# A change to a kernel

A Trainium2 kernel in raw Bass. Each change is traced through the code before it is run; then its result is given, and at the end why.

## The inputs

From the reference program:

~~~python
D_MODEL = 2048
BATCH = 1
SEQ = 512
DEPTH = 1
S5_WIDTH = D_MODEL // 4
S5_GROUP = 16
S5_GROUPS = S5_WIDTH // S5_GROUP
S5_STATE = 64
S5_DT_MIN = 1e-3
S5_DT_MAX = 1e-1
POOL_WIDTH = D_MODEL // 4
POOL_WINDOWS = (2, 4, 8, 16)
POOL_NGROUPS = len(POOL_WINDOWS)
POOL_GROUP = POOL_WIDTH // POOL_NGROUPS
GLA_HEADS = 4
GLA_V_WIDTH = D_MODEL // 2
GLA_K_WIDTH = GLA_V_WIDTH // 2
GLA_DK = GLA_K_WIDTH // GLA_HEADS
GLA_DV = GLA_V_WIDTH // GLA_HEADS
GLA_GATE_RANK = 16
GLA_TAU = 16.0
GLA_CHUNK = 64
MIX_WIDTH = S5_WIDTH + POOL_WIDTH + GLA_V_WIDTH
IN_SPLITS = (S5_WIDTH, POOL_WIDTH, GLA_K_WIDTH, GLA_K_WIDTH, GLA_V_WIDTH, GLA_GATE_RANK, GLA_V_WIDTH)
IN_WIDTH = sum(IN_SPLITS)
D_FF = 5632
CONV_WIDTH = 3
PLE_DIM = 256
EPS = 1e-6
kernel_name = "hymba_s5_pool_gla_hybrid"
~~~

The reference program's inputs, by name, type and shape:

~~~text
x: float32 [1, 512, 2048]
p: float32 [1, 1, 512, 256]
norm_mix_w: float32 [1, 2048]
w_in: float32 [1, 2048, 4112]
s5_a_re: float32 [1, 32, 64]
s5_a_im: float32 [1, 32, 64]
s5_log_dt: float32 [1, 32]
s5_b_re: float32 [1, 32, 64, 16]
s5_b_im: float32 [1, 32, 64, 16]
s5_c_re: float32 [1, 32, 16, 64]
s5_c_im: float32 [1, 32, 16, 64]
s5_d: float32 [1, 512]
s5_w_glu: float32 [1, 512, 512]
s5_b_glu: float32 [1, 512]
pool_w: float32 [1, 4, 128, 128]
pool_scale: float32 [1, 512]
gla_w_a2: float32 [1, 16, 512]
gla_b_a: float32 [1, 512]
gla_norm_w: float32 [1, 256]
w_out: float32 [1, 2048, 2048]
norm_ffn_w: float32 [1, 2048]
w_up: float32 [1, 2048, 11264]
conv_w: float32 [1, 3, 5632]
conv_b: float32 [1, 5632]
w_down: float32 [1, 5632, 2048]
norm_ple_w: float32 [1, 2048]
w_ple: float32 [1, 256, 2048]
w_pg: float32 [1, 2048, 2048]
final_norm_w: float32 [2048]
~~~

## The kernel

This version passes the check below. Parts that the changes do not touch are left out, as marked.

~~~python
from contextlib import ExitStack, contextmanager
import math
import concourse.bass as bass
from concourse import mybir
P = 128
SEQ = 512
D = 2048
KT = D // P
D_FF = 5632
FT = D_FF // P
QUARTERS = 4
QT = FT // QUARTERS
PLE_KT = 2
# ... lines 14 to 17 left out
PAIRS = 16
STATES = 64
POOL_TILES = 4
HEADS = 4
CHUNK = 64
CHUNKS = SEQ // CHUNK
DV = 256
RANK = 16
N_U, N_Q, N_K, N_G, N_V, N_POOL, N_R = 0, 4, 8, 12, 13, 21, 25
IN_TILES = 33
OUT0 = IN_TILES
FFN0 = OUT0 + KT
UP = 2 * QT
PER_QUARTER = UP + KT
PLE0 = FFN0 + QUARTERS * PER_QUARTER
# ... lines 33 to 45 left out
TWO_PI = 2.0 * math.pi
INV_2PI = 1.0 / TWO_PI
PI2_A = 6.28125
PI2_B = round((TWO_PI - PI2_A) * 2 ** 20) / 2 ** 20
PI2_C = TWO_PI - PI2_A - PI2_B
TO_INT = 1.5 * 2.0 ** 23
TO_2_16 = 1.5 * 2.0 ** 7
SIN_SCALE = 6.283185
# ... lines 54 to 60 left out
        self.sem, self.at, self.n = sem, 0, 0
# ... lines 62 to 67 left out
def repeat(eng, times, **per):
    start = {k: c.at for k, (c, _) in per.items()}
    seen = {k: c.n for k, (c, _) in per.items()}
    with eng.Fori(0, times) as i:
        for k, (c, m) in per.items():
            c.at = start[k] + i * m
        yield i
    for k, (c, m) in per.items():
        assert c.n - seen[k] == m, (k, c.n - seen[k], m)
        c.at, c.n = start[k] + times * m, seen[k] + times * m
def build(nc, A):
    with ExitStack() as ctx:
        def sb(name, shape, dt=F32, where=ctx):
            return where.enter_context(nc.sbuf_tensor(name, shape, dt))
        def sem(name):
            return ctx.enter_context(nc.semaphore(name))
        xs_hi = sb("xs_hi", [P, KT, SEQ], F32R)
        xs_lo = sb("xs_lo", [P, KT, SEQ], F32R)
# ... lines 86 to 88 left out
        Y = sb("Y", [P, KT, SEQ])
# ... lines 90 to 94 left out
        def par(name, i=0, n=1):
            if isinstance(i, int):
                return params[:, PC[name] + i:PC[name] + i + n]
            return params[:, bass.ds(i + PC[name], n)]
        mix = ExitStack()
        QKV = sb("QKV", [P, KT, SEQ], where=mix)
# ... lines 101 to 107 left out
        CM = sb("CM", [P, 2, PAIRS, 32], where=s5)
        s5s = sb("s5s", [P, 17, PAIRS], where=s5)
# ... lines 110 to 125 left out
        mix.close()
        outp = ExitStack()
# ... lines 128 to 145 stand in the diff
        v_im = [Y[:, 14 + b, :] for b in range(2)]
        B_in = [QKV[:, 8 + c, :] for c in range(2)]
        B_bar = [QKV[:, 10 + c, :] for c in range(2)]
        B_prod = QKV[:, 12, :]
# ... lines 150 to 152 left out
        glu_gate = [Y[:, 9, :], Y[:, 10, :], Y[:, 11, :], Y[:, 15, :]]
        window = [Y[:, 12, :], Y[:, 13, :]]
# ... lines 155 to 161 stand in the diff
        sq_used = sem("sq_used")
        s5_in = sem("s5_in")
# ... lines 164 to 167 left out
        p_in = sem("p_in")
        w_in = [sem(f"w_landed{s}") for s in range(2)]
        hi_made = sem("hi_made")
        lo_made = sem("lo_made")
        tile_done = sem("tile_done")
        evacuated = sem("evacuated")
        xs_hi_made = sem("xs_hi_made")
        xs_lo_made = sem("xs_lo_made")
        ones_set = sem("ones_set")
        squared = sem("squared")
        sum_spread = sem("sum_spread")
        var_made = sem("var_made")
        root_made = sem("root_made")
# ... lines 181 to 187 stand in the diff
        cm_made = sem("cm_made")
        trig_made = sem("trig_made")
# ... lines 190 to 236 left out
        mid_lo_made = sem("mid_lo_made")
        p_hi_made = sem("p_hi_made")
        p_lo_made = sem("p_lo_made")
# ... lines 240 to 247 left out
        h_made = sem("h_made")
        step_turns = sem("step_turns")
        turns_made = sem("turns_made")
        diag_made = sem("diag_made")
# ... lines 252 to 254 left out
        lo_begun = sem("lo_begun")
        scaled = sem("scaled")
# ... lines 257 to 262 stand in the diff
        def landed(eng, c, e=0):
            eng.wait_ge(w_in[c % 2], (e + c // 2 + 1) * 16)
        def in_width(n):
            return W_G if n == N_G else W_FULL
        def in_bank(n):
            return n if n < 4 else n % 2
# ... lines 269 to 272 left out
        def _(sp):
# ... lines 274 to 277 left out
            for n in range(IN_TILES):
                src = A["w_in_g"] if n == N_G else A["w_in"][n - (n > N_G)]
# ... lines 280 to 297 left out
                if n == HEAD_SLOT + 2:
                    sp.wait_ge(states_made, PAIRS)
                    sp.dma_start(Y[:, 12:16, :], A["w_glu"]).then_inc(glu_in, 16)
                if n == HEAD_SLOT + 5:
                    sp.wait_ge(glu_done, 4)
                    sp.dma_start(w_pool, A["w_pool"]).then_inc(wpool_in, 16)
            for s in range(2):
                weights(OUT0 + s, 0, A["w_out"][s], W_FULL)
            sp.wait_ge(y_gla_made, 2 * HEADS)
            for g in range(4):
                sp.dma_start(x_res[:, 4 * g:4 * g + 4, :], A["x"][:, 4 * g:4 * g + 4, :]).then_inc(xres_in[g], 16)
            with sp.Fori(1, KT // 2) as i:
                for s in range(2):
                    weights(OUT0 + s, i, A["w_out"][2 * i + s], W_FULL)
            with sp.Fori(0, QUARTERS) as q:
                with sp.Fori(0, QT) as i:
                    for s in range(2):
                        weights(FFN0 + s, q * HALF_Q + i, A["w_up"][q * UP + 2 * i + s], W_FULL)
                with sp.Fori(0, KT // 2) as i:
                    for s in range(2):
# ... lines 318 to 324 stand in the diff
                for s in range(2):
                    weights(PG0 + s, i, A["w_pg"][2 * i + s], W_FULL)
            for t in range(KT):
                from_pool = t % 3 == 2 and t // 3 < POOL_OUT
                j = t // 3 if from_pool else POOL_OUT + t - min((t + 1) // 3, POOL_OUT)
                sp.wait_ge(*((out_pool_made, j + 1) if from_pool else (out_made, j + 1 - POOL_OUT)))
                sp.dma_start(A["out"][:, j, :], Y[:, j, :]).then_inc(written, 16)
            sp.wait_ge(written, 16 * KT)
        @block.tensor
        def _(pe):
            def product(out, w_h, w_l, x_h, x_l, first, last):
# ... lines 336 to 348 stand in the diff
                nc.tensor.matmul(out[:], ones[:], src, start=True, stop=True).then_inc(sum_spread, 1)
            def sum_tokens(n_squares, parts, out, done):
                if n_squares:
                    pe.wait_ge(sq_used, n_squares)
                for j in range(4):
                    for e, src in enumerate(parts):
                        m = nc.tensor.matmul(out[:, j:j + 1], src[:, j * P:(j + 1) * P], ones[:, 0:1],
                                             start=e == 0, stop=e == len(parts) - 1)
                m.then_inc(done, 1)
# ... lines 358 to 389 left out
            def glu(j):
                if j == 0:
                    pe.wait_ge(gelu_made, S5_TILES)
                    pe.wait_ge(glu_in, 16)
                if j == 1:
                    pe.wait_ge(logits_out, 1)
                if j == 2:
                    pe.wait_ge(sc_masked, 1)
                if j == 3:
                    pe.wait_ge(glu_sig, 3)
                for k in range(S5_TILES):
                    m = nc.tensor.matmul(bank[(6, 7, 5, 5)[j]][:], Y[:, 12 + k, j * P:(j + 1) * P], Y[:, k, :],
                                         start=k == 0, stop=k == S5_TILES - 1)
                m.then_inc(glu_done, 1)
# ... lines 404 to 460 left out
            def head_o(h):
# ... lines 462 to 464 left out
                for e in range(2):
                    es = slice(e * P, (e + 1) * P)
                    for j in range(4):
                        nc.tensor.matmul(bank[6 + e][:, j * P:(j + 1) * P], v_tok[:, j, es], sc[:, j, :],
                                         start=True, stop=False, skip_group_check=True)
                        for c in (2 * j, 2 * j + 1):
                            if c >= 1:
                                ts = slice(c * CHUNK, (c + 1) * CHUNK)
# ... lines 473 to 482 left out
            for n in range(IN_TILES):
                pe.wait_ge(*((lo_begun, 1) if n == 0 else (lo_made, n + 1)))
                if n >= 4:
                    pe.wait_ge(evacuated, n - 1)
                def before(k, n=n):
                    if n == 0:
# ... lines 489 to 498 stand in the diff
                            glu(3)
                        if n in (HEAD_SLOT + 5, HEAD_SLOT + 7):
                            mix_pool(n - HEAD_SLOT - 4)
                        if n in norm_slot:
                            head_norm(norm_slot.index(n))
                    if k == KT - 4 and n in norm_slot:
# ... lines 505 to 511 stand in the diff
                    read_states(n - READ_SLOT)
                if BU_SLOT <= n < BU_SLOT + PAIRS:
                    bu(n - BU_SLOT)
                s = n - HEAD_SLOT
                if s >= 3 and s % 2 == 1:
# ... lines 517 to 529 stand in the diff
                    mix_pool(s - 4)
            for n in (OUT0, OUT0 + 1):
                pe.wait_ge(lo_made, n + 1)
                pe.wait_ge(evacuated, n - 1)
                def before(k, n=n):
                    if n == OUT0:
                        pe.wait_ge(xs_lo_made, KT + k + 1)
                tile(n % 2, bank[n % 2][:], xs_hi, xs_lo, KT, before)
            with pe.Fori(1, KT // 2) as i:
# ... lines 539 to 563 stand in the diff
                slot = (PLE0 + s) % 2
# ... lines 565 to 574 left out
            with pe.Fori(0, KT // 2) as i:
                for s in range(2):
                    pe.wait_ge(lo_made, 2 * i + (PG0 + s + 1))
# ... lines 578 to 584 stand in the diff
            link_count = Count(a_link)
            def link(ins):
                act.wait_ge(a_link, link_count.inc(ins))
            def w_half(c, e=0, width=W_FULL, used=0):
                landed(act, c, e)
                act.wait_ge(tile_done, 2 * e + (c - 1 - used))
# ... lines 591 to 594 left out
            def x_half(k, gain=None):
                scale = 1.0 if gain is None else par(gain, k)
                nc.scalar.activation(xs_hi[:, k, :], Y[:, k, :], ACT.Identity, scale=scale).then_inc(xs_hi_made, 1)
            def square(src, used, made):
                act.wait_ge(evacuated, made)
                act.wait_ge(sq_used, used)
                nc.scalar.activation(sq[:], src, ACT.Square).then_inc(squared, 1)
# ... lines 602 to 650 left out
            def gate_glu(j):
                act.wait_ge(glu_done, j + 1)
                nc.scalar.activation(glu_gate[j], bank[(6, 7, 5, 5)[j]][:], ACT.Sigmoid,
                                     bias=par("b_glu", j)).then_inc(glu_sig, 1)
            def silu_r(k):
# ... lines 656 to 661 stand in the diff
                    x_half(k, "mix")
                if g == 0:
                    landed(act, 0)
                    for half in range(2):
                        hs = slice(half * D // 2, (half + 1) * D // 2)
# ... lines 667 to 684 stand in the diff
            nc.scalar.activation(rstd[:], bank[7][:], ACT.Copy).then_inc(rstd_made, 1)
            for n in range(2, IN_TILES):
# ... lines 687 to 715 left out
                if s in (5, 7, 9):
# ... lines 717 to 727 stand in the diff
                elif k < 8:
# ... lines 729 to 732 left out
            with act.Fori(0, KT // 2 - 1) as i:
                for s in range(2):
                    w_half(OUT0 + 2 + s, i)
# ... lines 736 to 745 stand in the diff
                e = q * HALF_Q + i
                f = q * QT + i
                w_half(FFN0 + 2, e, width)
                act.wait_ge(conv_made, f + 1)
                nc.scalar.activation(silu_g[:], conv_acc[:], ACT.Silu).then_inc(silu_made, 1)
                act.wait_ge(mid_made, f + 1)
# ... lines 752 to 758 stand in the diff
                with act.Fori(0, KT // 2 - 1) as i:
                    for s in range(2):
# ... lines 761 to 773 stand in the diff
                    landed(act, PG0)
                    act.wait_ge(ple_done, PLE_PER)
                    nc.scalar.activation(w_hi[PG0 % 2][:], w_raw[PG0 % 2][:], ACT.Copy).then_inc(hi_made, 1)
                act.wait_ge(ple_done, k + 1)
                nc.scalar.activation(ple[:, k, :], bank[3 + k % 4][:], ACT.Copy).then_inc(ple_out, 1)
            w_first(PG0 + 1)
            root(2, rstd[:], val[:])
            def gate(i, s, last):
# ... lines 782 to 788 left out
                src = Y[:, j, :] if isinstance(i, int) else Y[:, bass.ds(j, 1), :]
# ... lines 790 to 801 left out
        def _(dve):
            tt, ts, stt = nc.vector.tensor_tensor, nc.vector.tensor_scalar, nc.vector.scalar_tensor_tensor
            links = Count(v_link)
            def link(ins):
                dve.wait_ge(v_link, links.inc(ins))
            def w_rest(c, e=0, width=W_FULL):
                dve.wait_ge(hi_made, 2 * e + (c + 1))
                tt(w_lo[c % 2][:, 0:width], w_raw[c % 2][:, 0:width], w_hi[c % 2][:, 0:width].bitcast(F32),
                   ALU.subtract).then_inc(lo_made, 1)
            def x_rest(k, stage, gain=None):
                dve.wait_ge(xs_hi_made, stage * KT + k + 1)
                hi = xs_hi[:, k, :].bitcast(F32)
                if gain is None:
                    ins = tt(xs_lo[:, k, :], Y[:, k, :], hi, ALU.subtract)
                else:
                    ins = stt(xs_lo[:, k, :], Y[:, k, :], par(gain, k), hi, ALU.mult, ALU.subtract)
                ins.then_inc(xs_lo_made, 1)
            def add_square(n):
                dve.wait_ge(squared, n + 1)
                tt(ss[:], ss[:], sq[:], ALU.add).then_inc(sq_used, 1)
                dve.wait_ge(sq_used, n + 1)
# ... lines 823 to 828 left out
            def rms(n, spread, v):
                dve.wait_ge(sum_spread, n + 1)
                ts(v, spread[:], 1.0 / D, EPS, ALU.mult, ALU.add).then_inc(var_made, 1)
# ... lines 832 to 840 stand in the diff
                   y.unsqueeze(2).to_broadcast([P, 4, P]), ALU.mult).then_inc(diag, 1)
            def evacuate(n):
                dve.wait_ge(tile_done, n + 1)
                m = RANK if n == N_G else P
                if n < N_Q:
                    dst = Y[:, n, :]
                elif n < N_G:
                    dst = QKV[:, n - N_Q, :]
                elif n == N_G:
                    dst = g_lr[:]
                elif n < N_POOL:
                    dst = QKV[:, 8 + n - N_V, :]
                elif n < N_R:
                    dst = Y[:, 4 + n - N_POOL, :]
                else:
                    if n == N_R + 4:
                        dve.wait_ge(pooled, POOL_TILES)
                    if n == N_R + 6:
# ... lines 859 to 913 stand in the diff
                link(stt(turns[:], iota_t[:], col[1], turns[:], ALU.mult, ALU.subtract))
                link(stt(turns[:], iota_t[:], col[2], turns[:], ALU.mult, ALU.add))
                ts(turns[:], turns[:], 0.5, -0.5, ALU.min, ALU.max).then_inc(turns_made, 1)
            def rotate_scan(i):
# ... lines 918 to 923 stand in the diff
                tt(re, b_re, cos, ALU.mult)
# ... lines 925 to 973 left out
                ins.then_inc(S_made, 1)
# ... lines 975 to 980 stand in the diff
                    m = stt(o, o, par("gla_w", e), bank[2][:], ALU.mult, ALU.mult)
# ... lines 982 to 986 left out
            def scale_pool(g):
                dve.wait_ge(pool_mixed, g + 1)
# ... lines 989 to 994 stand in the diff
                if g == 0:
                    for half in range(2):
                        dve.wait_ge((hi_begun, hi_made)[half], 1)
                        hs = slice(half * D // 2, (half + 1) * D // 2)
                        tt(w_lo[0][:, hs], w_raw[0][:, hs], w_hi[0][:, hs].bitcast(F32),
                           ALU.subtract).then_inc((lo_begun, lo_made)[half], 1)
            w_rest(1)
            for k in range(KT):
                dve.wait_ge(squared, k + 1)
                tt(x_ss, x_ss, x_sq[k % 2], ALU.add).then_inc(sq_used, 1)
# ... lines 1005 to 1015 stand in the diff
            for n in range(2, IN_TILES):
# ... lines 1017 to 1022 left out
                if s in (5, 7):
# ... lines 1024 to 1032 stand in the diff
                    dve.wait_ge(sc_zeroed, 1)
                if s in (0, 2, 4, 6):
# ... lines 1035 to 1042 left out
                    add_skip((n - READ_SLOT) // 4)
                if s in (0, 2, 4, 6):
# ... lines 1045 to 1064 stand in the diff
                out = bank[(OUT0 + s) % 2][:] if isinstance(i, int) else bank[(OUT0 + s) % 2][:].unsqueeze(1)
# ... lines 1066 to 1083 stand in the diff
                e, f = q * HALF_Q + i, q * QT + i
                n = PER_QUARTER * q + 2 * i
                dve.wait_ge(tile_done, n + (FFN0 + 1))
                tt(conv_in[:, 2:], bank[FFN0 % 2][:], rstd[:], ALU.mult).then_inc(evacuated, 1)
                dve.wait_ge(evacuated, n + (FFN0 + 1))
# ... lines 1089 to 1108 left out
            def add_down(q, i, s, follow, width):
# ... lines 1110 to 1115 left out
                else:
                    y, out = Y[:, bass.ds(j, 1), :], out.unsqueeze(1)
# ... lines 1118 to 1124 stand in the diff
                up_pair(q, QT - 1, W_DOWN)
# ... lines 1126 to 1136 stand in the diff
                    w_rest(PG0)
# ... lines 1138 to 1144 stand in the diff
                if follow is not None:
                    w_rest(*follow)
                if isinstance(i, int):
                    y, g, v, gate = Y[:, j, :], ple[:, j, :], val[:], conv_acc[:]
                else:
                    y, g = Y[:, bass.ds(j, 1), :], ple[:, bass.ds(j, 1), :]
                    v, gate = val[:].unsqueeze(1), conv_acc[:].unsqueeze(1)
# ... lines 1152 to 1164 stand in the diff
            for j in range(POOL_OUT, KT):
# ... lines 1166 to 1175 stand in the diff
                if i >= 1:
# ... lines 1177 to 1186 left out
            for g in range(POOL_TILES):
                pool.wait_ge(evacuated, N_POOL + g + 1)
                z = Y[:, 4 + g, :]
                src = z
# ... lines 1191 to 1238 left out
    def blocks(a):
        b = np.zeros((2, STATES, PAIRS, 2, 16), a.dtype)
        for g in range(2):
            b[g, :, :, g, :] = a[g::2].transpose(1, 0, 2)
        return b.reshape(P, 1, PAIRS, 32)
# ... lines 1244 to 1260 left out
    A = {n: nc.dram_tensor(f"in_{n}", arrays[n].shape, mybir.dt.from_np(arrays[n].dtype), kind="ExternalInput").ap()
         for n in INPUTS}
# ... lines 1263 to 1267 left out
~~~

## The check

Each version is built for the chip and then run in the instruction-level simulator with its race detector on. The run must end, and the outputs must be finite and agree with the reference within bounds. A version can fail by a data race, a semaphore race, a deadlock, NaN or inf, wrong values, a read of memory that it has not written, or a refusal by the build. The simulator fills memory that was never written with NaN and refuses most reads of bytes that still belong to an earlier tile.

## Change 1, to the kernel above

~~~diff
--- before.py
+++ after.py
@@ -128,18 +128,21 @@
         x_res = sb("x_res", [P, KT, SEQ], where=outp)
         outp.close()
         pg = ExitStack()
-        p_hi = sb("p_hi", [P, PLE_KT, SEQ], F32R, pg)
-        p_lo = sb("p_lo", [P, PLE_KT, SEQ], F32R, pg)
         ple = sb("ple", [P, KT, SEQ], where=pg)
         pg.close()
         mid_hi = sb("mid_hi", [P, QT, SEQ], F32R)
         mid_lo = sb("mid_lo", [P, QT, SEQ], F32R)
-        conv_in = sb("conv_in", [P, SEQ + 2])
+        parts_p = ExitStack()
+        p_lo = sb("p_lo", [P, PLE_KT, SEQ], F32R, parts_p)
+        p_hi = sb("p_hi", [P, PLE_KT, SEQ], F32R, parts_p)
+        parts_p.close()
         conv_acc = sb("conv_acc", [P, SEQ])
         silu_g = sb("silu_g", [P, SEQ])
+        conv_in = sb("conv_in", [P, SEQ + 2])
         val = sb("val", [P, SEQ])
         sq = sb("sq", [P, SEQ])
         ss = sb("ss", [P, SEQ])
+        p_raw = [conv_acc[:], silu_g[:]]
         cos_t = [Y[:, 8 + b, :] for b in range(2)]
         sin_t = [Y[:, 10 + b, :] for b in range(2)]
         v_re = [Y[:, 12 + b, :] for b in range(2)]
@@ -155,7 +158,6 @@
         w_pool = Y[:, 14, :]
         k_tail = k_tok[:].rearrange("p j t -> p (j t)")
         x_diag = QKV[:, 5, :]
-        p_raw = [conv_acc, silu_g]
         bank = [ctx.enter_context(nc.psum_tensor(f"bank{b}", [P, SEQ], F32)) for b in range(8)]
         params_in = sem("params_in")
         x_in = [sem(f"x_in{g}") for g in range(4)]
@@ -181,7 +183,10 @@
         rstd_made = sem("rstd_made")
         dt_made = sem("dt_made")
         exp_in = sem("exp_in")
+        size_made = sem("size_made")
         step_trig = sem("step_trig")
+        inverse_made = sem("inverse_made")
+        step_split = sem("step_split")
         bbar_made = sem("bbar_made")
         b_turned = sem("b_turned")
         bt_made = sem("bt_made")
@@ -257,6 +262,7 @@
         copied = sem("copied")
         hi_begun = sem("hi_begun")
         decay_made = sem("decay_made")
+        front_read = sem("front_read")
         out_pool_made = sem("out_pool_made")
         W_FULL, W_G, W_DOWN = D, KT * RANK, QT * P
         HALF_Q = PER_QUARTER // 2
@@ -318,7 +324,7 @@
                         weights(FFN0 + UP + s, q * HALF_Q + i, A["w_down"][q * KT + 2 * i + s], W_DOWN)
             sp.wait_ge(mid_lo_made, FT)
             for k in range(PLE_KT):
-                sp.dma_start(p_raw[k][:], A["p"][:, k, :]).then_inc(p_in, 16)
+                sp.dma_start(p_raw[k], A["p"][:, k, :]).then_inc(p_in, 16)
             for s in range(2):
                 weights(PLE0 + s, 0, A["w_ple"][s], W_FULL)
             with sp.Fori(0, KT // 2) as i:
@@ -336,13 +342,15 @@
                 nc.tensor.matmul(out, w_h, x_h, start=first, stop=False)
                 nc.tensor.matmul(out, w_h, x_l, start=False, stop=False)
                 return nc.tensor.matmul(out, w_l, x_h, start=False, stop=last)
-            def tile(slot, out, x_h, x_l, kts, before=None, m=P):
+            def tile(slot, out, x_h, x_l, kts, before=None, m=P, front=False):
                 for k in range(kts):
                     if before is not None:
                         before(k)
                     ks = slice(k * m, (k + 1) * m)
                     last = product(out, w_hi[slot][:, ks], w_lo[slot][:, ks], x_h[:, k, :], x_l[:, k, :],
                                    k == 0, k == kts - 1)
+                    if front and k == kts // 2 - 1:
+                        last.then_inc(front_read, 1)
                 last.then_inc(tile_done, 1)
             def spread_sum(n_squares, src, out):
                 pe.wait_ge(sq_used, n_squares)
@@ -489,10 +497,10 @@
                         if k == KT // 2:
                             pe.wait_ge(lo_made, 1)
                         pe.wait_ge(xs_lo_made, k + 1)
-                    if n == 2 and k == 4:
+                    if n == 2 and k == 8:
                         pe.wait_ge(ones_set, 1)
                         sum_tokens(KT, [x_ss], bank[7], sum_spread)
-                    if n == 2 and k == 10:
+                    if n == 3 and k == 1:
                         spread(diag_made, 1, x_diag, bank[7], rstd_spread)
                     if k == KT // 2:
                         if n == HEAD_SLOT + 3:
@@ -505,7 +513,7 @@
                         h = norm_slot.index(n)
                         spread(o_diag, h + 1, QKV[:, h, :], bank[2], o_spread)
                 m = RANK if n == N_G else P
-                tile(n % 2, bank[in_bank(n)][0:m, :], xs_hi, xs_lo, KT, before, m)
+                tile(n % 2, bank[in_bank(n)][0:m, :], xs_hi, xs_lo, KT, before, m, front=n == IN_TILES - 1)
                 if n == 3:
                     turn_b()
                 if READ_SLOT <= n < READ_SLOT + PAIRS:
@@ -517,13 +525,13 @@
                     head_o((s - 3) // 2)
                 if s in (0, 2, 4, 6):
                     head_logits(s // 2)
+                if s == 1:
+                    glu(0)
+                    glu(1)
                 if s in (1, 3, 5, 7):
                     head_turn((s - 1) // 2)
                 if s in (2, 4, 6, 8):
                     head_kv((s - 2) // 2)
-                if s == 1:
-                    glu(0)
-                    glu(1)
                 if s == 2:
                     glu(2)
                 if s in (4, 6):
@@ -539,25 +547,37 @@
                 for s in range(2):
                     pe.wait_ge(lo_made, 2 * i + (OUT0 + s + 1))
                     pe.wait_ge(evacuated, 2 * i + (OUT0 + s - 1))
-                    tile((OUT0 + s) % 2, bank[(OUT0 + s) % 2][:], xs_hi, xs_lo, KT)
-            spread_sum(2 * KT, ss[:], bank[2])
-            with pe.Fori(0, QUARTERS) as q:
-                with pe.Fori(0, QT) as i:
-                    for s in range(2):
-                        n = PER_QUARTER * q + 2 * i + (FFN0 + s)
-                        pe.wait_ge(lo_made, n + 1)
-                        pe.wait_ge(evacuated, n - 1)
-                        before = (lambda k: pe.wait_ge(xs_lo_made, 2 * KT + k + 1)) if s == 0 else None
-                        tile((FFN0 + s) % 2, bank[(FFN0 + s) % 2][:], xs_hi, xs_lo, KT, before)
+                    tile((OUT0 + s) % 2, bank[(OUT0 + s) % 2][:], xs_hi, xs_lo, KT, front=s == 1)
+            def up_pair(q, i):
+                first = isinstance(i, int)
+                for s in range(2):
+                    n = PER_QUARTER * q + 2 * i + (FFN0 + s)
+                    pe.wait_ge(lo_made, n + 1)
+                    pe.wait_ge(evacuated, n - 1)
+                    def before(k, s=s):
+                        if s == 0:
+                            pe.wait_ge(xs_lo_made, 2 * KT + k + 1)
+                        if first and s == 0 and k == 6:
+                            spread_sum(2 * KT, ss[:], bank[2])
+                    tile((FFN0 + s) % 2, bank[(FFN0 + s) % 2][:], xs_hi, xs_lo, KT, before)
+            def down_tiles(q):
                 with pe.Fori(0, KT // 2) as i:
                     for s in range(2):
                         n = PER_QUARTER * q + 2 * i + (FFN0 + UP + s)
                         pe.wait_ge(lo_made, n + 1)
                         pe.wait_ge(evacuated, n - 1)
-                        def before(k, s=s, q=q):
+                        def before(k, s=s):
                             if s == 0 and k in (0, QT - 1):
                                 pe.wait_ge(mid_lo_made, QT * q + (QT - 1 if k == 0 else QT))
                         tile((FFN0 + UP + s) % 2, bank[(FFN0 + UP + s) % 2][:], mid_hi, mid_lo, QT, before)
+            up_pair(0, 0)
+            with pe.Fori(1, QT) as i:
+                up_pair(0, i)
+            down_tiles(0)
+            with pe.Fori(1, QUARTERS) as q:
+                with pe.Fori(0, QT) as i:
+                    up_pair(q, i)
+                down_tiles(q)
             pe.wait_ge(p_lo_made, PLE_KT)
             for s in range(2):
                 pe.wait_ge(lo_made, PLE0 + s + 1)
@@ -578,7 +598,8 @@
                     pe.wait_ge(evacuated, 2 * i + (PG0 - 2 + s - 1))
                     before = (lambda k: pe.wait_ge(xs_lo_made, 3 * KT + k + 1)) if s == 0 else None
                     tile((PG0 + s) % 2, bank[(PG0 + s) % 2][:], xs_hi, xs_lo, KT, before)
-            sum_tokens((3 + QUARTERS) * KT, [ss], bank[2], sum_spread)
+            pe.wait_ge(squared, (3 + QUARTERS) * KT)
+            sum_tokens((3 + QUARTERS) * KT - 1, [ss, sq], bank[2], sum_spread)
             spread(diag_made, 2, val[:], bank[2], rstd_spread)
         @block.scalar
         def _(act):
@@ -656,6 +677,7 @@
                 act.wait_ge(evacuated, N_R + k + 1)
                 nc.scalar.activation(Y[:, 8 + k, :], Y[:, 8 + k, :], ACT.Silu).then_inc(r_silu, 1)
             act.wait_ge(params_in, 16)
+            nc.scalar.activation(s5s[:, 0, :], par("log_dt", 0, PAIRS), ACT.Exp).then_inc(dt_made, 1)
             for g in range(4):
                 act.wait_ge(x_in[g], 16)
                 for k in range(X_GROUPS[g], X_GROUPS[g + 1]):
@@ -667,18 +689,17 @@
                         nc.scalar.activation(w_hi[0][:, hs], w_raw[0][:, hs],
                                              ACT.Copy).then_inc((hi_begun, hi_made)[half], 1)
             w_first(1)
+            act.wait_ge(exp_in, 1)
+            nc.scalar.activation(s5s[:, 3, :], s5s[:, 1, :], ACT.Exp).then_inc(size_made, 1)
             for k in range(KT):
                 if k >= 2:
                     act.wait_ge(sq_used, k - 1)
                 nc.scalar.activation(x_sq[k % 2], Y[:, k, :], ACT.Square).then_inc(squared, 1)
                 if k == KT // 2 - 1:
                     w_half(2)
-            nc.scalar.activation(s5s[:, 0, :], par("log_dt", 0, PAIRS), ACT.Exp).then_inc(dt_made, 1)
-            act.wait_ge(exp_in, 1)
-            nc.scalar.activation(s5s[:, 3, :], s5s[:, 1, :], ACT.Exp)
-            act.wait_ge(step_turns, 1)
-            nc.scalar.activation(s5s[:, 9, :], s5s[:, 6, :], ACT.Sin, scale=SIN_SCALE)
-            nc.scalar.activation(s5s[:, 10, :], s5s[:, 6, :], ACT.Sin, scale=math.pi).then_inc(step_trig, 1)
+                    act.wait_ge(step_turns, 1)
+                    nc.scalar.activation(s5s[:, 9, :], s5s[:, 6, :], ACT.Sin, scale=SIN_SCALE)
+                    nc.scalar.activation(s5s[:, 10, :], s5s[:, 6, :], ACT.Sin, scale=math.pi).then_inc(step_trig, 1)
             w_half(3)
             root(0, norm4[:, 1, :], norm4[:, 0, :])
             act.wait_ge(rstd_spread, 1)
@@ -717,11 +738,12 @@
                     silu_r(s - 5)
                     silu_r(s - 4)
             silu_r(6)
-            act.wait_ge(tile_done, IN_TILES)
+            act.wait_ge(front_read, 1)
             for k in range(KT):
-                if k == 4:
+                if k == KT // 2:
+                    act.wait_ge(tile_done, IN_TILES)
                     silu_r(7)
-                if k == KT // 2:
+                if k == KT - 4:
                     w_half(IN_TILES + 1)
                 if k < 4:
                     act.wait_ge(y_s5_made, 4)
@@ -736,10 +758,14 @@
                     square(Y[:, bass.ds(2 * i + s, 1), :], 2 * i + (KT + s), 2 * i + (OUT0 + s + 1))
             w_half(FFN0)
             square(Y[:, KT - 2, :], 2 * KT - 2, FFN0 - 1)
-            square(Y[:, KT - 1, :], 2 * KT - 1, FFN0)
+            act.wait_ge(front_read, KT // 2)
             for k in range(KT):
+                if k == KT // 2:
+                    act.wait_ge(tile_done, FFN0)
                 x_half(k, "ffn")
-                if k == KT // 2 - 1:
+                if k == KT // 2:
+                    square(Y[:, KT - 1, :], 2 * KT - 1, FFN0)
+                if k == KT - 4:
                     w_half(FFN0 + 1)
             root(1, rstd[:], val[:])
             def up_pair(q, i, width):
@@ -752,7 +778,7 @@
                 dst = mid_hi[:, i, :] if isinstance(i, int) else mid_hi[:, bass.ds(i, 1), :]
                 nc.scalar.activation(dst, val[:], ACT.Copy).then_inc(mid_hi_made, 1)
                 w_half(FFN0 + 3, e, width)
-            with act.Fori(0, QUARTERS) as q:
+            def quarter(q, last):
                 with act.Fori(0, QT - 1) as i:
                     up_pair(q, i, W_FULL)
                 up_pair(q, QT - 1, W_DOWN)
@@ -761,13 +787,16 @@
                         w_half(FFN0 + UP + 2 + s, q * HALF_Q + i, W_DOWN)
                         square(Y[:, bass.ds(2 * i + s, 1), :], KT * q + 2 * i + (2 * KT + s),
                                PER_QUARTER * q + 2 * i + (FFN0 + UP + s + 1))
+                if last:
+                    act.wait_ge(p_in, 16 * PLE_KT)
+                    for k in range(PLE_KT):
+                        nc.scalar.activation(p_hi[:, k, :], p_raw[k], ACT.Copy).then_inc(p_hi_made, 1)
                 for s in range(2):
                     w_half(FFN0 + PER_QUARTER + s, q * HALF_Q)
                     square(Y[:, KT - 2 + s, :], KT * q + (3 * KT - 2 + s), PER_QUARTER * q + (FFN0 + PER_QUARTER - 1 + s))
-            act.wait_ge(p_in, 16 * PLE_KT)
-            act.wait_ge(tile_done, PLE0)
-            for k in range(PLE_KT):
-                nc.scalar.activation(p_hi[:, k, :], p_raw[k][:], ACT.Copy).then_inc(p_hi_made, 1)
+            with act.Fori(0, QUARTERS - 1) as q:
+                quarter(q, False)
+            quarter(QUARTERS - 1, True)
             for k in range(KT):
                 x_half(k, "ple")
                 if k == 10:
@@ -832,9 +861,11 @@
                 dve.wait_ge(root_made, n + 1)
                 newton(rstd[:], v, spread[:]).then_inc(rstd_made, 1)
                 dve.wait_ge(rstd_made, n + 1)
-            def rms_small(src, scale, made, root, diag, n, dst):
+            def rms_small(src, scale, made, root, diag, n, dst, between=None):
                 v, y, t = norm4[:, 0, :], norm4[:, 1, :], norm4[:, 2, :]
                 ts(v, src[:, 0:4], scale, EPS, ALU.mult, ALU.add).then_inc(made, 1)
+                if between is not None:
+                    between()
                 dve.wait_ge(root, n)
                 link(newton(y, v, t))
                 tt(dst.rearrange("p (j t) -> p j t", t=P), ident[:].unsqueeze(1).to_broadcast([P, 4, P]),
@@ -859,55 +890,11 @@
                         dve.wait_ge(pool_mixed, POOL_TILES)
                     dst = Y[:, 8 + n - N_R, :]
                 tt(dst, bank[in_bank(n)][0:m, :], rstd[0:m, :], ALU.mult).then_inc(evacuated, 1)
-            def s5_constants():
-                a_re, a_im = par("a_re", 0, PAIRS), par("a_im", 0, PAIRS)
-                c = [s5s[:, k, :] for k in range(17)]
-                dve.wait_ge(dt_made, 1)
-                tt(c[1], a_re, c[0], ALU.mult).then_inc(exp_in, 1)
-                link(tt(c[2], a_im, c[0], ALU.mult))
-                link(ts(c[4], c[2], INV_2PI, TO_INT, ALU.mult, ALU.add))
-                link(ts(c[4], c[4], TO_INT, None, ALU.subtract))
-                link(stt(c[5], c[4], -PI2_A, c[2], ALU.mult, ALU.add))
-                link(stt(c[5], c[4], -PI2_B, c[5], ALU.mult, ALU.add))
-                link(stt(c[5], c[4], -PI2_C, c[5], ALU.mult, ALU.add))
-                link(ts(c[6], c[5], INV_2PI, 0.5, ALU.mult, ALU.min))
-                ts(c[6], c[6], -0.5, None, ALU.max).then_inc(step_turns, 1)
-                dve.wait_ge(step_turns, 1)
-                link(ts(c[7], c[6], TO_2_16, None, ALU.add))
-                link(ts(c[7], c[7], TO_2_16, None, ALU.subtract))
-                link(tt(c[8], c[6], c[7], ALU.subtract))
-                dve.wait_ge(step_trig, 1)
-                link(tt(c[10], c[10], c[10], ALU.mult))
-                link(ts(c[10], c[10], -2.0, 1.0, ALU.mult, ALU.add))
-                link(tt(c[11], c[3], c[10], ALU.mult))
-                link(tt(c[12], c[3], c[9], ALU.mult))
-                link(ts(c[11], c[11], -1.0, None, ALU.add))
-                link(tt(c[13], a_re, a_re, ALU.mult))
-                link(tt(c[14], a_im, a_im, ALU.mult))
-                link(tt(c[13], c[13], c[14], ALU.add))
-                link(nc.vector.reciprocal(c[13], c[13]))
-                link(tt(c[14], c[11], a_re, ALU.mult))
-                link(tt(c[15], c[12], a_im, ALU.mult))
-                link(tt(c[14], c[14], c[15], ALU.add))
-                link(tt(c[14], c[14], c[13], ALU.mult))
-                link(tt(c[15], c[12], a_re, ALU.mult))
-                link(tt(c[16], c[11], a_im, ALU.mult))
-                link(tt(c[15], c[15], c[16], ALU.subtract))
-                link(tt(c[15], c[15], c[13], ALU.mult))
-                dve.wait_ge(s5_in, 80)
-                def blocks(a):
-                    return a.rearrange("p (i c) -> p i c", c=32)
-                f = [c[14 + z].unsqueeze(2).to_broadcast([P, PAIRS, 32]) for z in range(2)]
-                link(tt(blocks(B_bar[0]), blocks(B_in[0]), f[0], ALU.mult))
-                link(tt(blocks(B_prod), blocks(B_in[1]), f[1], ALU.mult))
-                link(tt(B_bar[0], B_bar[0], B_prod, ALU.subtract))
-                link(tt(blocks(B_bar[1]), blocks(B_in[1]), f[0], ALU.mult))
-                link(tt(blocks(B_prod), blocks(B_in[0]), f[1], ALU.mult))
-                tt(B_bar[1], B_bar[1], B_prod, ALU.add).then_inc(bbar_made, 1)
-                ts(CM[:, 1, :, :], CM[:, 1, :, :], -1.0, None, ALU.mult).then_inc(cm_made, 1)
             def find_turns(i):
                 col = [s5s[:, k, i:i + 1] for k in (6, 7, 8)]
-                if i >= 1:
+                if i == 0:
+                    dve.wait_ge(step_split, 1)
+                else:
                     dve.wait_ge(trig_made, i)
                 link(ts(turns[:], iota_t[:], col[0], TO_INT, ALU.mult, ALU.add))
                 link(ts(turns[:], turns[:], TO_INT, None, ALU.subtract))
@@ -918,6 +905,8 @@
                 cos, sin, re, im = cos_t[i % 2], sin_t[i % 2], v_re[i % 2], v_im[i % 2]
                 b_re, b_im = bank[2 + 2 * (i % 2)][:], bank[3 + 2 * (i % 2)][:]
                 size = s5s[:, 3, i:i + 1].to_broadcast([P, SEQ])
+                if i == 0:
+                    dve.wait_ge(size_made, 1)
                 dve.wait_ge(trig_made, i + 1)
                 link(ts(cos, cos, -2.0, 1.0, ALU.mult, ALU.add))
                 dve.wait_ge(bu_made, i + 1)
@@ -975,6 +964,9 @@
             def head_rms(h):
                 dve.wait_ge(o_summed, h + 1)
                 rms_small(bank[2], 1.0 / DV, o_var, o_root, o_diag, h + 1, QKV[:, h, :])
+                if h == HEADS - 1:
+                    for k in range(KT // 4):
+                        x_rest(k, 1)
                 dve.wait_ge(o_spread, h + 1)
                 for e in range(2):
                     o = QKV[:, 8 + 2 * h + e, :]
@@ -989,6 +981,12 @@
                 ts(Y[:, 4 + g, :], bank[5][:], par("pscale", g), None, ALU.mult).then_inc(y_pool_made, 1)
             nc.vector.memset(ones[:], 1.0).then_inc(ones_set, 1)
             link(nc.vector.memset(x_ss, 0.0))
+            a_re, a_im, inverse, square = par("a_re", 0, PAIRS), par("a_im", 0, PAIRS), s5s[:, 13, :], s5s[:, 16, :]
+            dve.wait_ge(params_in, 16)
+            link(tt(inverse, a_re, a_re, ALU.mult))
+            link(tt(square, a_im, a_im, ALU.mult))
+            link(tt(inverse, inverse, square, ALU.add))
+            nc.vector.reciprocal(inverse, inverse).then_inc(inverse_made, 1)
             for g in range(4):
                 for k in range(X_GROUPS[g], X_GROUPS[g + 1]):
                     x_rest(k, 0, "mix")
@@ -1005,11 +1003,9 @@
                 dve.wait_ge(sq_used, k + 1)
                 if k == KT // 2 - 1:
                     w_rest(2)
-            s5_constants()
-            w_rest(3)
+            dve.wait_ge(s5_in, 80)
             dve.wait_ge(sum_spread, 1)
-            dve.wait_ge(s5_in, 80)
-            rms_small(bank[7], 1.0 / D, var_made, root_made, diag_made, 1, x_diag)
+            rms_small(bank[7], 1.0 / D, var_made, root_made, diag_made, 1, x_diag, between=lambda: w_rest(3))
             dve.wait_ge(rstd_made, 1)
             evacuate(0)
             evacuate(1)
@@ -1024,9 +1020,14 @@
                     scale_pool(s - 4)
                 if s in (5, 7, 9, 10):
                     head_rms((s - 5) // 2 if s < 10 else 3)
+                if n == IN_TILES - 1:
+                    for k in range(KT // 4, KT // 2):
+                        x_rest(k, 1)
                 evacuate(n)
                 if s in (2, 4, 6, 8):
                     head_state((s - 2) // 2)
+                if s in (4, 6):
+                    scale_pool(s - 4)
                 if s == 0:
                     dve.wait_ge(y_added, 4)
                     nc.vector.memset(sc[:], 0.0).then_inc(sc_zeroed, 1)
@@ -1045,20 +1046,17 @@
                     head_scale(s // 2)
                 if s in (1, 3, 5, 7):
                     head_mask((s - 1) // 2)
-                if s in (4, 6):
-                    scale_pool(s - 4)
                 if s in (5, 7, 9):
                     gate_r(s - 5)
                     gate_r(s - 4)
-            for k in range(KT):
-                if k == 4:
+            for k in range(KT // 2, KT):
+                if k == KT - 2:
                     gate_r(6)
                     gate_r(7)
                 x_rest(k, 1)
-                if k == KT // 2 - 1:
-                    w_rest(IN_TILES + 1)
+            w_rest(IN_TILES + 1)
             link(nc.vector.memset(ss[:], 0.0))
-            def add_x(i, s, follow):
+            def add_x(i, s, follow, square=True):
                 j = 2 * i + s
                 dve.wait_ge(tile_done, j + (OUT0 + 1))
                 row = (lambda a: a[:, j, :]) if isinstance(i, int) else (lambda a: a[:, bass.ds(j, 1), :])
@@ -1066,18 +1064,22 @@
                 tt(row(Y), row(x_res), out, ALU.add).then_inc(evacuated, 1)
                 if follow is not None:
                     w_rest(*follow)
-                add_square(j + KT)
+                if square:
+                    add_square(j + KT)
             for g in range(4):
                 dve.wait_ge(xres_in[g], 16)
             with repeat(dve, KT // 2 - 1, links=(links, 0)) as i:
                 for s in range(2):
                     add_x(i, s, (OUT0 + 2 + s, i))
             add_x(KT // 2 - 1, 0, (FFN0,))
-            add_x(KT // 2 - 1, 1, None)
-            for k in range(KT):
+            for k in range(KT // 2):
                 x_rest(k, 2, "ffn")
-                if k == KT // 2 - 1:
-                    w_rest(FFN0 + 1)
+            add_x(KT // 2 - 1, 1, None, square=False)
+            for k in range(KT // 2, KT):
+                x_rest(k, 2, "ffn")
+                if k == KT // 2 + 1:
+                    add_square(2 * KT - 1)
+            w_rest(FFN0 + 1)
             rms(1, bank[2], val[:])
             link(nc.vector.memset(conv_in[:], 0.0))
             def up_pair(q, i, width):
@@ -1118,7 +1120,7 @@
                 tt(y, y, out, ALU.add).then_inc(evacuated, 1)
                 w_rest(follow, q * HALF_Q + (i if width == W_DOWN else 0), width)
                 add_square(KT * q + j + 2 * KT)
-            with repeat(dve, QUARTERS, links=(links, 2 * QT + 1)) as q:
+            def quarter(q, last):
                 with repeat(dve, QT - 1, links=(links, 2)) as i:
                     up_pair(q, i, W_FULL)
                 link(nc.vector.memset(ss[:], 0.0))
@@ -1126,11 +1128,15 @@
                 with repeat(dve, KT // 2 - 1, links=(links, 0)) as i:
                     for s in range(2):
                         add_down(q, i, s, FFN0 + UP + 2 + s, W_DOWN)
+                if last:
+                    for k in range(PLE_KT):
+                        dve.wait_ge(p_hi_made, k + 1)
+                        tt(p_lo[:, k, :], p_raw[k], p_hi[:, k, :].bitcast(F32), ALU.subtract).then_inc(p_lo_made, 1)
                 for s in range(2):
                     add_down(q, KT // 2 - 1, s, FFN0 + PER_QUARTER + s, W_FULL)
-            for k in range(PLE_KT):
-                dve.wait_ge(p_hi_made, k + 1)
-                tt(p_lo[:, k, :], p_raw[k][:], p_hi[:, k, :].bitcast(F32), ALU.subtract).then_inc(p_lo_made, 1)
+            with repeat(dve, QUARTERS - 1, links=(links, 2 * QT + 1)) as q:
+                quarter(q, False)
+            quarter(QUARTERS - 1, True)
             for k in range(KT):
                 x_rest(k, 3, "ple")
                 if k == 10:
@@ -1138,7 +1144,7 @@
             w_rest(PG0 + 1)
             rms(2, bank[2], val[:])
             link(nc.vector.memset(ss[:], 0.0))
-            def add_gated(i, s, follow):
+            def add_gated(i, s, follow, square=True):
                 j = 2 * i + s
                 dve.wait_ge(tile_done, j + (PG0 - 2 + 1))
                 tt(conv_acc[:], bank[(PG0 + s) % 2][:], rstd[:], ALU.mult).then_inc(evacuated, 1)
@@ -1152,13 +1158,14 @@
                 dve.wait_ge(gate_made, j + 1)
                 link(tt(v, gate, g, ALU.mult))
                 tt(y, y, v, ALU.add).then_inc(h_made, 1)
-                dve.wait_ge(h_made, j + 1)
-                add_square(j + (2 + QUARTERS) * KT)
+                if square:
+                    dve.wait_ge(h_made, j + 1)
+                    add_square(j + (2 + QUARTERS) * KT)
             with repeat(dve, KT // 2 - 1, links=(links, 2)) as i:
                 for s in range(2):
                     add_gated(i, s, (PG0 + 2 + s, i))
             for s in range(2):
-                add_gated(KT // 2 - 1, s, None)
+                add_gated(KT // 2 - 1, s, None, square=s == 0)
             dve.wait_ge(sum_spread, 4)
             rms_small(bank[2], 1.0 / D, var_made, root_made, diag_made, 4, val[:])
             dve.wait_ge(copied, 1)
@@ -1166,10 +1173,59 @@
                 stt(Y[:, j, :], Y[:, j, :], par("final", j), rstd[:], ALU.mult, ALU.mult).then_inc(out_made, 1)
         @block.gpsimd
         def _(pool):
-            tt = nc.gpsimd.tensor_tensor
+            tt, ts = nc.gpsimd.tensor_tensor, nc.gpsimd.tensor_scalar
             links = Count(p_link)
             def link(ins):
                 pool.wait_ge(p_link, links.inc(ins))
+            def s5_constants():
+                a_re, a_im = par("a_re", 0, PAIRS), par("a_im", 0, PAIRS)
+                c = [s5s[:, k, :] for k in range(17)]
+                pool.wait_ge(params_in, 16)
+                pool.wait_ge(dt_made, 1)
+                tt(c[1], a_re, c[0], ALU.mult).then_inc(exp_in, 1)
+                link(tt(c[2], a_im, c[0], ALU.mult))
+                link(ts(c[4], c[2], INV_2PI, TO_INT, ALU.mult, ALU.add))
+                link(ts(c[4], c[4], TO_INT, None, ALU.subtract))
+                link(ts(c[12], c[4], -PI2_A, None, ALU.mult))
+                link(tt(c[5], c[12], c[2], ALU.add))
+                link(ts(c[12], c[4], -PI2_B, None, ALU.mult))
+                link(tt(c[5], c[12], c[5], ALU.add))
+                link(ts(c[12], c[4], -PI2_C, None, ALU.mult))
+                link(tt(c[5], c[12], c[5], ALU.add))
+                link(ts(c[6], c[5], INV_2PI, 0.5, ALU.mult, ALU.min))
+                ts(c[6], c[6], -0.5, None, ALU.max).then_inc(step_turns, 1)
+                pool.wait_ge(step_turns, 1)
+                link(ts(c[7], c[6], TO_2_16, None, ALU.add))
+                link(ts(c[7], c[7], TO_2_16, None, ALU.subtract))
+                tt(c[8], c[6], c[7], ALU.subtract).then_inc(step_split, 1)
+                pool.wait_ge(step_trig, 1)
+                pool.wait_ge(size_made, 1)
+                link(tt(c[10], c[10], c[10], ALU.mult))
+                link(ts(c[10], c[10], -2.0, 1.0, ALU.mult, ALU.add))
+                link(tt(c[11], c[3], c[10], ALU.mult))
+                link(tt(c[12], c[3], c[9], ALU.mult))
+                link(ts(c[11], c[11], -1.0, None, ALU.add))
+                pool.wait_ge(inverse_made, 1)
+                link(tt(c[14], c[11], a_re, ALU.mult))
+                link(tt(c[15], c[12], a_im, ALU.mult))
+                link(tt(c[14], c[14], c[15], ALU.add))
+                link(tt(c[14], c[14], c[13], ALU.mult))
+                link(tt(c[15], c[12], a_re, ALU.mult))
+                link(tt(c[16], c[11], a_im, ALU.mult))
+                link(tt(c[15], c[15], c[16], ALU.subtract))
+                link(tt(c[15], c[15], c[13], ALU.mult))
+                pool.wait_ge(s5_in, 80)
+                def blocks(a):
+                    return a.rearrange("p (i c) -> p i c", c=32)
+                f = [c[14 + z].unsqueeze(2).to_broadcast([P, PAIRS, 32]) for z in range(2)]
+                link(tt(blocks(B_bar[0]), blocks(B_in[0]), f[0], ALU.mult))
+                link(tt(blocks(B_prod), blocks(B_in[1]), f[1], ALU.mult))
+                link(tt(B_bar[0], B_bar[0], B_prod, ALU.subtract))
+                link(tt(blocks(B_bar[1]), blocks(B_in[1]), f[0], ALU.mult))
+                link(tt(blocks(B_prod), blocks(B_in[0]), f[1], ALU.mult))
+                tt(B_bar[1], B_bar[1], B_prod, ALU.add).then_inc(bbar_made, 1)
+                ts(CM[:, 1, :, :], CM[:, 1, :, :], -1.0, None, ALU.mult).then_inc(cm_made, 1)
+            s5_constants()
             for i in range(PAIRS):
                 cos, sin, re, im = cos_t[i % 2], sin_t[i % 2], v_re[i % 2], v_im[i % 2]
                 pool.wait_ge(scanned, i + 1)
~~~

### Trace

1. The hunks, in order:
   - `p_hi`, `p_lo` leave `pg` for a closed stack `parts_p`; `conv_in` moves behind `silu_g`; `p_raw` becomes APs.
   - Semaphores `size_made`, `inverse_made`, `step_split`, `front_read` are new.
   - PE: `tile` can increment `front_read`; the norm sums move to n=2, k=8 and n=3, k=1; `glu(0)`, `glu(1)` precede `head_turn`; the first up pair is peeled with `spread_sum` at k=6; the last sum reads `[ss, sq]`.
   - ACT: step exps and sines move earlier; `xs_hi` is rewritten after `front_read`; the last quarter is peeled and makes `p_hi`.
   - DVE: `s5_constants` leaves, the reciprocal stays; `x_rest` stages 1 and 2 are split; `scale_pool` moves; the last quarter is peeled with `p_lo`; two `add_square` calls change.
   - Pool: gains `s5_constants`.

2. Overlay bytes, counted from the end of `mid_lo`. `p_lo` is 0–4096 and `p_hi` 4096–8192. After the close, `conv_acc` is 0–2048, `silu_g` 2048–4096, `conv_in` 4096–6152, `val` 6176–8224. So `p_lo[k]` lies exactly on `p_raw[k]`, and `p_hi` on `conv_in` and most of `val`. `sq` and `ss` keep their addresses, and the final top does not grow.

3. Can `p_hi` land on live `val` or `conv_in`? SP loads `p_raw` only after `sp.wait_ge(mid_lo_made, FT)`, when the 44th up pair has consumed them; ACT writes `p_hi` after `p_in` reaches 32. `mid_hi`/`mid_lo` no longer share bytes with `p_hi`, so the removed `tile_done` wait protected an alias that is gone. DVE subtracts in place at equal addresses after `p_hi_made` k+1, which follows ACT's read of `p_raw[k]`.

4. Who overwrites `p_hi` while PE still reads it? The first is `rms(2, bank[2], val[:])`. Before it DVE runs `w_rest(PG0 + 1)`, which waits for ACT's `w_first(PG0 + 1)`, issued after the loop whose last wait is `act.wait_ge(ple_done, k + 1)` with k=15. All sixteen ple tiles are done by then. `conv_acc` is written later still.

5. Can the peeled last quarter cycle? ACT waits `p_in` after its seven down pairs. SP reaches the p DMAs after issuing weights for down tiles 14 and 15, whose slots need `w_rest` of tiles 12 and 13, done in DVE trip i=5. DVE then waits only `p_hi_made`. No cycle. Links: 2(QT-1)+1+2 = 2·QT+1 = 23, matching the `repeat` argument; q=3 then uses plain integers.

6. Pool constants. Inputs: `params_in`, then `dt_made` from ACT's exp; `exp_in` feeds ACT's `size_made`; `step_turns` feeds the two sines. ACT waits for `exp_in` after `w_first(1)` and for `step_turns` at k=7; Pool needs only earlier ACT work for each, so neither blocks the other. `c[3]` is guarded by `size_made` on Pool and in `rotate_scan`; `c[6..8]` by `step_split` in `find_turns(0)`. `c[13]` comes from DVE under `inverse_made`, with `c[16]` reused only afterwards. Nearly every dependent pair has `link`; `c[8]` increments `step_split` after the link of `c[7]`. All operands are SBUF, which GpSimd may use; the Trainium skill's GPSIMD page bars only PSUM and warns that consecutive Pool instructions are no barrier between cores, which the links answer. Splitting each fused step into multiply and add leaves the same arithmetic apart from rounding.

7. `B_in` and `B_prod`, formerly read on DVE, are later overwritten by `evacuate(13)` onward on DVE. Now `turn_b` waits for the turned matrix after tile 3, so tile 13's completion follows `bbar_made`. That wait is in left-out lines, but PE reads `B_bar` there. `CM` is written after `s5_in` 80 and signalled by `cm_made`.

8. Start of the input tiles. PE n=2, k=8 needs `sq_used` 16; DVE gets there through `w_rest(2)`, fed by `w_half(2)`, which precedes ACT's `step_turns` wait. `rms_small` increments `var_made`, runs `w_rest(3)` (ACT `w_half(3)`, tile 1 done), then waits `root_made`. PE n=3 needs `lo_made` 4, already supplied, then `diag_made` 1 at k=1. No circle.

9. Stage 1 front. `front_read` becomes 1 after k=7 of n=32. ACT rewrites `xs_hi[0..7]`, and waits `tile_done` 33 at k=8. DVE `x_rest(0..3)` sits in `head_rms(3)` after `o_diag` is made, so PE can pass its k=12 spread; `x_rest(4..7)` precedes `evacuate(32)`, and on ACT `silu_r(7)`, at k=8, is the first to need that. Gates 6 and 7 come at DVE k=14, before `x_rest(14)`; x halves 8 to 13 need only earlier gates if the left-out ACT wait counts per tile, as the `elif k < 8` form suggests.

10. Stage 2 front. Increments: 1 plus seven trips with s=1 gives 8 = `KT // 2`. ACT k=8 waits tile 48's completion, then squares `Y[15]` after x_half(8). DVE adds `Y[15]` after `x_rest(7)`, and `add_square(31)` follows `x_rest(9)`. ACT's square needs `sq_used` 31 from `add_square(30)`, already issued. PE's k=6 `spread_sum` waits 32, and nothing DVE needs before that lies behind it on PE.

11. Last sum. Squares total 7·16 = 112; adds total 111, agreeing with both PE waits. `sq` then holds square 111, unadded, and the two-part matmul group includes it. The final `stt` of `Y[15]` lost its `h_made` wait; `sum_spread` 4 follows `squared` 112, and that square reads the finished `Y[15]`, so order is carried.

12. `glu(0)`/`glu(1)` ahead of `head_turn(0)`: between them they wait for `gelu_made`, `glu_in`, `logits_out`. The producers of `logits_out` and the banks of `head_turn` are left out; no printed line makes `logits_out` depend on the turn. `scale_pool(0)` now precedes `head_scale(2)`, but `head_state(1)` ahead of it already waits near the same point of PE's slot.

13. No fault is found. The riskiest new access is the `p_hi`/`val` overlay, closed by `act.wait_ge(ple_done, k + 1)` through `w_rest(PG0 + 1)`. What remains is the unprinted head slots, where a hang would be the likeliest trouble. The forecast is a pass.

Verdict before the run: it passes the check (chance of passing: 82 in 100).

### Result

The version passed the check.

## Why change 1 passed

A near version read memory that it had not written, or went out of bounds:

~~~text
RuntimeError: Attempt to read data for sbuf tensor p_hi (id: 45) accessed memory that's potentially conflicting with
  - mid_lo (line 81, 
~~~

From that version to this one:

~~~diff
--- before.py
+++ after.py
@@ -130,16 +130,18 @@
         pg = ExitStack()
         ple = sb("ple", [P, KT, SEQ], where=pg)
-        p_hi = sb("p_hi", [P, PLE_KT, SEQ], F32R, pg)
-        p_lo = sb("p_lo", [P, PLE_KT, SEQ], F32R, pg)
-        p_raw = sb("p_raw", [P, PLE_KT, SEQ], where=pg)
         pg.close()
         mid_hi = sb("mid_hi", [P, QT, SEQ], F32R)
         mid_lo = sb("mid_lo", [P, QT, SEQ], F32R)
-        conv_in = sb("conv_in", [P, SEQ + 2])
+        parts_p = ExitStack()
+        p_lo = sb("p_lo", [P, PLE_KT, SEQ], F32R, parts_p)
+        p_hi = sb("p_hi", [P, PLE_KT, SEQ], F32R, parts_p)
+        parts_p.close()
         conv_acc = sb("conv_acc", [P, SEQ])
         silu_g = sb("silu_g", [P, SEQ])
+        conv_in = sb("conv_in", [P, SEQ + 2])
         val = sb("val", [P, SEQ])
         sq = sb("sq", [P, SEQ])
         ss = sb("ss", [P, SEQ])
+        p_raw = [conv_acc[:], silu_g[:]]
         cos_t = [Y[:, 8 + b, :] for b in range(2)]
         sin_t = [Y[:, 10 + b, :] for b in range(2)]
@@ -311,5 +313,4 @@
             for g in range(4):
                 sp.dma_start(x_res[:, 4 * g:4 * g + 4, :], A["x"][:, 4 * g:4 * g + 4, :]).then_inc(xres_in[g], 16)
-            sp.dma_start(p_raw[:], A["p"]).then_inc(p_in, 16)
             with sp.Fori(1, KT // 2) as i:
                 for s in range(2):
@@ -322,4 +323,7 @@
                     for s in range(2):
                         weights(FFN0 + UP + s, q * HALF_Q + i, A["w_down"][q * KT + 2 * i + s], W_DOWN)
+            sp.wait_ge(mid_lo_made, FT)
+            for k in range(PLE_KT):
+                sp.dma_start(p_raw[k], A["p"][:, k, :]).then_inc(p_in, 16)
             for s in range(2):
                 weights(PLE0 + s, 0, A["w_ple"][s], W_FULL)
@@ -753,7 +757,4 @@
                     w_half(OUT0 + 2 + s, i)
                     square(Y[:, bass.ds(2 * i + s, 1), :], 2 * i + (KT + s), 2 * i + (OUT0 + s + 1))
-            act.wait_ge(p_in, 16)
-            for k in range(PLE_KT):
-                nc.scalar.activation(p_hi[:, k, :], p_raw[:, k, :], ACT.Copy).then_inc(p_hi_made, 1)
             w_half(FFN0)
             square(Y[:, KT - 2, :], 2 * KT - 2, FFN0 - 1)
@@ -778,5 +779,5 @@
                 nc.scalar.activation(dst, val[:], ACT.Copy).then_inc(mid_hi_made, 1)
                 w_half(FFN0 + 3, e, width)
-            with act.Fori(0, QUARTERS) as q:
+            def quarter(q, last):
                 with act.Fori(0, QT - 1) as i:
                     up_pair(q, i, W_FULL)
@@ -787,7 +788,14 @@
                         square(Y[:, bass.ds(2 * i + s, 1), :], KT * q + 2 * i + (2 * KT + s),
                                PER_QUARTER * q + 2 * i + (FFN0 + UP + s + 1))
+                if last:
+                    act.wait_ge(p_in, 16 * PLE_KT)
+                    for k in range(PLE_KT):
+                        nc.scalar.activation(p_hi[:, k, :], p_raw[k], ACT.Copy).then_inc(p_hi_made, 1)
                 for s in range(2):
                     w_half(FFN0 + PER_QUARTER + s, q * HALF_Q)
                     square(Y[:, KT - 2 + s, :], KT * q + (3 * KT - 2 + s), PER_QUARTER * q + (FFN0 + PER_QUARTER - 1 + s))
+            with act.Fori(0, QUARTERS - 1) as q:
+                quarter(q, False)
+            quarter(QUARTERS - 1, True)
             for k in range(KT):
                 x_half(k, "ple")
@@ -1064,7 +1072,4 @@
                 for s in range(2):
                     add_x(i, s, (OUT0 + 2 + s, i))
-            for k in range(PLE_KT):
-                dve.wait_ge(p_hi_made, k + 1)
-                tt(p_lo[:, k, :], p_raw[:, k, :], p_hi[:, k, :].bitcast(F32), ALU.subtract).then_inc(p_lo_made, 1)
             add_x(KT // 2 - 1, 0, (FFN0,))
             for k in range(KT // 2):
@@ -1116,5 +1121,5 @@
                 w_rest(follow, q * HALF_Q + (i if width == W_DOWN else 0), width)
                 add_square(KT * q + j + 2 * KT)
-            with repeat(dve, QUARTERS, links=(links, 2 * QT + 1)) as q:
+            def quarter(q, last):
                 with repeat(dve, QT - 1, links=(links, 2)) as i:
                     up_pair(q, i, W_FULL)
@@ -1124,6 +1129,13 @@
                     for s in range(2):
                         add_down(q, i, s, FFN0 + UP + 2 + s, W_DOWN)
+                if last:
+                    for k in range(PLE_KT):
+                        dve.wait_ge(p_hi_made, k + 1)
+                        tt(p_lo[:, k, :], p_raw[k], p_hi[:, k, :].bitcast(F32), ALU.subtract).then_inc(p_lo_made, 1)
                 for s in range(2):
                     add_down(q, KT // 2 - 1, s, FFN0 + PER_QUARTER + s, W_FULL)
+            with repeat(dve, QUARTERS - 1, links=(links, 2 * QT + 1)) as q:
+                quarter(q, False)
+            quarter(QUARTERS - 1, True)
             for k in range(KT):
                 x_rest(k, 3, "ple")
~~~

The place most likely to break is where the split input `p_hi`/`p_lo` lives between its making and the ple tiles' reads. In the near version `pg` held `ple` (32768 bytes per partition), then `p_hi`, and closed before `mid_hi` and `mid_lo` (22528 bytes each) reused the space. By printed allocation order `p_hi` lay at 32768–36864, inside `mid_lo` at 22528–45056. ACT and DVE filled `p_hi` and `p_lo` before the quarters; the up pairs then wrote `mid_lo` over them, and the later read of `p_hi` (likely a ple matmul on PE) found `mid_lo`'s bytes. The part of the message that is shown names that pair.

Here `parts_p` opens after `mid_lo`, so `p_hi` covers `conv_in` and 2016 bytes of `val`, and `p_lo` covers `conv_acc` and `silu_g`. `sp.wait_ge(mid_lo_made, FT)` (44) holds the p loads until the last up pair is through with these buffers; ACT splits after `p_in` reaches 32. The next writer, `rms(2, bank[2], val[:])`, stands behind `w_rest(PG0 + 1)`.

The kernel before the change also put `p_hi` under `mid_hi`; `act.wait_ge(tile_done, PLE0)` protected it by splitting after the last down tile. The rule, from code and message: bytes reused after a stack closes belong to the last writer. The near version on a chip: not run.

The trace in hindsight. The forecast was right. Steps 2 to 4 decided it: the new layout, the load held behind `mid_lo_made` at 44, and the next writer of `val` held behind the ple tiles. Step 3 also named the alias with `mid_hi`/`mid_lo` that the near version hit.



Step 7's wait in `turn_b`, step 9's gate order and slot position, step 11's final square and step 12's producers of `logits_out` rested on left-out lines. The pass settles, in the simulator only, the open doubt about a hang in the head slots.

To carry over. When a buffer from a closed allocation stack is filled earlier or moved, lay out the bytes of every tensor allocated after the close, and check that none of them that shares the buffer's bytes is written between the fill and the last read.
